# A change to a kernel

A Trainium2 kernel in Tile for eight cores. Each change is traced through the code before it is run; then its result is given, and at the end why.

## The inputs

From the reference program:

~~~python
D_MODEL = 1024
BATCH = 1
SEQ = 512
DEPTH = 2
D_BRANCH = 512
D_MIX = 3 * D_BRANCH
A_HEADS = 4
A_QK_DIM = 64
A_V_DIM = 2 * A_QK_DIM
A_QK_COLS = A_HEADS * 2 * A_QK_DIM
A_V_COLS = A_HEADS * A_V_DIM
B_HEADS = 4
B_QK_DIM = 64
B_V_DIM = 128
B_QK_COLS = B_HEADS * B_QK_DIM
B_V_COLS = B_HEADS * B_V_DIM
RET_CHUNK = 128
ROPE_BASE = 10000.0
C_GROUPS = 4
C_GROUP_DIM = D_BRANCH // C_GROUPS
POOL_WINDOWS = (2, 4, 8, 16)
NUM_BUCKETS = 32
MAX_DISTANCE = 128
Q_BLOCK = 128
EPS = 1e-6
COLUMN_SIZES = (A_QK_COLS, A_QK_COLS, A_V_COLS, D_BRANCH,
                B_QK_COLS, B_QK_COLS, B_V_COLS, D_BRANCH,
                D_BRANCH, D_BRANCH)
D_IN = 2 * A_QK_COLS + A_V_COLS + 2 * B_QK_COLS + B_V_COLS + 4 * D_BRANCH
kernel_name = "hybrid_diffattn_retention_pool_encoder"
_drawn_inputs = setup_float32
def setup_float32(seed: int = 0) -> dict:
    key = jax.random.key(0)
    ks = jax.random.split(key, 11)
    x = jax.random.normal(ks[0], (BATCH, SEQ, D_MODEL), jnp.float32)
    norm_w = 1.0 + 0.05 * jax.random.normal(ks[1], (DEPTH, D_MODEL), jnp.float32)
    w_in = jax.random.normal(ks[2], (DEPTH, D_MODEL, D_IN), jnp.float32) * D_MODEL ** -0.5
    diff_lambda = 0.1 * jax.random.normal(ks[3], (DEPTH, 4, A_QK_DIM), jnp.float32)
    diff_subln_w = 1.0 + 0.05 * jax.random.normal(ks[4], (DEPTH, A_V_DIM), jnp.float32)
    e = jnp.stack([5.0 + jnp.arange(B_HEADS, dtype=jnp.float32),
                   5.5 + jnp.arange(B_HEADS, dtype=jnp.float32)])
    ret_decay_logit = (jnp.log(jnp.power(2.0, e) - 1.0)[None]
                       + 0.05 * jax.random.normal(ks[5], (DEPTH, 2, B_HEADS), jnp.float32))
    pool_w = jax.random.normal(ks[6], (DEPTH, C_GROUPS, C_GROUP_DIM, C_GROUP_DIM), jnp.float32) * C_GROUP_DIM ** -0.5
    pool_scale = 0.5 + 0.1 * jax.random.normal(ks[7], (DEPTH, D_BRANCH), jnp.float32)
    w_out = jax.random.normal(ks[8], (DEPTH, D_MIX, D_MODEL), jnp.float32) * D_MIX ** -0.5
    rel_bias = 0.1 * jax.random.normal(ks[9], (NUM_BUCKETS, A_HEADS), jnp.float32)
    final_norm_w = 1.0 + 0.05 * jax.random.normal(ks[10], (D_MODEL,), jnp.float32)
    return {'x': x, 'norm_w': norm_w, 'w_in': w_in, 'diff_lambda': diff_lambda,
            'diff_subln_w': diff_subln_w, 'ret_decay_logit': ret_decay_logit,
            'pool_w': pool_w, 'pool_scale': pool_scale, 'w_out': w_out,
            'rel_bias': rel_bias, 'final_norm_w': final_norm_w}
def setup_float32(seed=0):
    import zlib
    import numpy as np
    out = dict(_drawn_inputs(seed))
    spreads = {}
    factors = {'diff_lambda': 4.214, 'diff_subln_w': 3.336}
    for name, (base, spread) in spreads.items():
        noise = np.random.default_rng([zlib.crc32(name.encode()), seed]).standard_normal(out[name].shape)
        drawn = base * np.exp(spread * noise) if base else spread * noise
        out[name] = __import__('jax').numpy.asarray(drawn.astype(out[name].dtype))
    for name, factor in factors.items():
        out[name] = (out[name] * factor).astype(out[name].dtype)
    return out
def setup_inputs():
    return {k: jnp.asarray(v).astype(jnp.bfloat16) for k, v in setup_float32(0).items()}
~~~

## The kernel

This version passes the check below.

~~~python
import math
import ml_dtypes
import numpy as np
from concourse import bass, mybir
from concourse.libnrt import (
    PhysicalAddress,
    get_dma_mask_from_physical,
    logical_to_physical_core_id,
)
from concourse.kernels.custom_comms.operand import DstId, remote_transfer
A = mybir.ActivationFunctionType
OP = mybir.AluOpType
AX = mybir.AxisListType
BF = mybir.dt.bfloat16
F32 = mybir.dt.float32
I16 = mybir.dt.int16
EPS = 1e-6
OFF = dict(aq=0, ak=512, av=1024, ag=1536, bq=2048, bk=2304, bv=2560, bg=3072, cu=3584, cg=4096)
def input_shard_spec():
    heads = ("core_b", "hbm")
    return {
        "x": (None, "core_a", None),
        "rel_bias": (None, heads),
        "pool_w": (None, heads, None, None),
        "pool_scale": (None, heads),
        "ret_decay_logit": (None, None, heads),
    }
def _bucket(d):
    half, exact = 16, 8
    n = np.abs(d)
    nf = np.maximum(n, 1).astype(np.float32)
    large = exact + (np.log(nf / np.float32(exact)) / np.float32(math.log(128 / exact))
                     * np.float32(half - exact)).astype(np.int32)
    large = np.minimum(large, half - 1)
    return np.where(d > 0, half, 0) + np.where(n < exact, n, large)
def _constants():
    bf = ml_dtypes.bfloat16
    eye = np.eye(128, dtype=np.float32)
    pair = (np.arange(128)[:, None] % 64 == np.arange(128)[None, :] % 64) * 0.125
    cc = np.concatenate([eye, eye[::-1], pair], 1)
    cb = np.zeros((8, 128, 320), np.float32)
    for c in range(8):
        j, h = c % 4, c // 4
        w = (2, 4, 8, 16)[j]
        s = np.arange(256) + 256 * h
        lo = np.clip(s - w // 2, 0, 512)
        hi = np.clip(s + (w - w // 2), 0, 512)
        inv = 1.0 / (hi - lo)
        at = 0
        for b, first, n in ((0, 0, 144), (1, 112, 144), (2, 240, 16), (3, 0, 16)):
            base = 256 * h + 128 * b if b < 2 else 256 * (1 - h) + 128 * (b - 2)
            sp = np.arange(128)[:, None] + base
            cb[c, :, at:at + n] = (((sp >= lo) & (sp < hi)) * inv - (sp == s))[:, first:first + n]
            at += n
    cf = np.zeros((2, 128, 259), np.float32)
    theta = 1.0 / (10000.0 ** np.linspace(0.0, 1.0, 32))
    for h in range(2):
        ang = theta[:, None] * (np.arange(256) + 256 * h)[None, :]
        cos, sin = np.cos(ang), np.sin(ang)
        cf[h, :, 0:256] = np.concatenate([cos, cos, -sin, sin], 0)
        cf[h, :, 256:259] = (2 * h - 1, h, 1 - h)
    oh = np.zeros((2, 32, 2, 512), np.float32)
    n = np.arange(512) - 255
    for h in range(2):
        for i, dd in enumerate((n, n + 256 * (1 - 2 * h))):
            oh[h, _bucket(dd), i, np.arange(512)] = 1.0
    return cc.astype(bf), cb.astype(bf), cf, oh.reshape(2, 32, 1024).astype(bf)
def _masks(ps, pds):
    n = len(pds)
    per = min(16 // n, 8)
    taken, out = 0, [0] * n
    order = sorted(range(n), key=lambda i: bin(get_dma_mask_from_physical(ps, pds[i])).count("1"))
    for i in order:
        free = get_dma_mask_from_physical(ps, pds[i]) & ~taken
        mine = [e for e in range(16) if free >> e & 1][:per]
        assert len(mine) == per
        out[i] = sum(1 << e for e in mine)
        taken |= out[i]
    return out
def _exchange(tc, cc, sem, sends, done):
    for arm in tc.SwitchCoreId([mybir.EngineType.Pool], n=512):
        r = arm.logical % 8
        todo = sends(r)
        pds = [logical_to_physical_core_id(arm.logical - r + d, arm.node_id_4, trn_type="TRN2") for d, _, _ in todo]
        transfers = []
        for pd, mask, (_, src, dst) in zip(pds, _masks(arm.pa.phys, pds), todo):
            pa = PhysicalAddress.from_phys(pd)
            transfers.append(remote_transfer(dst_ids=[DstId(rid=pa.rid, pnc=pa.pnc)], dma_engine_mask=mask,
                                             remote_sem=sem.sem, src=src, dst=dst))
        cc.remote_dma_fused(transfers, local_sem=done)
def kernel(tc, ins, outs):
    with tc.manual_schedule():
        _kernel(tc, ins, outs)
def _kernel(tc, ins, outs):
    nc = tc.nc
    cc_np, cb_np, cf_np, oh_np = _constants()
    cc_d = nc.inline_tensor(cc_np, name="cc_d")
    cb_d = nc.inline_tensor(cb_np, name="cb_d")
    cf_d = nc.inline_tensor(cf_np, name="cf_d")
    oh_d = nc.inline_tensor(oh_np, name="oh_d")
    scr = nc.dram_tensor("bias_scr", [1, 1024], BF)
    with (tc.sbuf_pool(name="sbuf", bufs=1) as pool, tc.sbuf_pool(name="work", bufs=2) as work,
          tc.psum_pool(name="ps", bufs=4) as pp, tc.psum_pool(name="ps2", bufs=2) as pp2):
        def T(shape, dt, name):
            return pool.tile(shape, dt, name=name)
        def bank(name, dt=F32):
            n = 512 if dt == F32 else 1024
            return pp.tile([128, n], dt, name=name, tag="bank")
        def pair_bank(name):
            return pp2.tile([128, 2, 512], F32, name=name, tag="pair")
        pid = nc.sync.partition_id()
        j = nc.sync.snap(pid % 4)
        h = nc.sync.snap(pid // 4)
        PK = [[T([128, 256], BF, f"pk{l}{i}") for i in range(2)] for l in range(2)]
        PV = [[T([128, 384], BF, f"pv{l}{b}") for b in range(2)] for l in range(2)]
        MX0 = [T([128, 4, 256], BF, f"mx0{i}") for i in range(3)]
        MX1 = [T([128, 4, 64], BF, f"mx1{i}") for i in range(3)]
        XR1 = T([128, 8, 64], BF, "xr1t")
        XT1 = [T([128, 4, 256], BF, f"xt1{i}") for i in range(2)]
        ST = T([4, 256], F32, "st")
        OB = T([128, 8, 512], BF, "OB")
        shared = [t[:] for t in (*PK[0], *PK[1], *PV[0], *PV[1], *MX0, *MX1, *XT1, XR1, ST, OB)]
        xr = [T([128, 1024], BF, f"xr{b}") for b in range(2)]
        CC = T([128, 384], BF, "CC")
        PR = T([40, 128], BF, "PR")
        rb = T([32, 1], BF, "rb")
        oh_s = T([32, 1024], BF, "oh_s")
        warm = T([128, 512], BF, "warm")
        nc.vector.memset(warm[:], 0.0)
        nc.vector.memset(PR[:], 0.0)
        nc.scalar.dma_start(out=xr[0][:], in_=ins["x"][0, 0:128])
        nc.scalar.dma_start(out=xr[1][:], in_=ins["x"][0, 128:256])
        nc.scalar.dma_start(out=CC[:], in_=cc_d[:, :])
        nc.scalar.dma_start(out=PR[0:16], in_=ins["norm_w"].rearrange("l (k p) -> (l k) p", p=128))
        nc.scalar.preload_act_table_set("natural_log_exp_and_others")
        dd = T([128, 384], F32, "dd")
        nc.gpsimd.iota(dd[:], [[1, 384]], base=-128, channel_multiplier=-1, allow_small_or_imprecise_dtypes=True)
        nc.gpsimd.dma_start(out=rb[:], in_=ins["rel_bias"][:, :])
        jp = nc.gpsimd.snap(nc.gpsimd.partition_id() % 4)
        dl = T([128, 2, 2], BF, "dl")
        nc.gpsimd.dma_start(out=dl[:].rearrange("p l a -> p (l a)"),
                            in_=ins["ret_decay_logit"].rearrange("l a o -> (o l a)").unsqueeze(0).broadcast_to([128, 4]))
        nc.gpsimd.dma_start(out=PR[16:18], in_=ins["diff_subln_w"][:, :])
        nc.gpsimd.dma_start(out=PR[18:20], in_=ins["pool_scale"][:, :])
        nc.gpsimd.dma_start(out=PR[20:22], in_=ins["norm_w"][1, bass.ds(jp * 256, 256)].rearrange("(k p) -> k p", p=128))
        nc.gpsimd.dma_start(out=PR[22:30, 0:64], in_=ins["diff_lambda"].rearrange("l a d -> (l a) d"))
        nc.gpsimd.dma_start(out=PR[32:40], in_=ins["final_norm_w"].rearrange("(k p) -> k p", p=128))
        W = [{n: T([128, 8, w], BF, f"W{n}{l}") for n, w in
              (("ak", 128), ("bkq", 128), ("aq", 128), ("vu", 384), ("ag", 128), ("bg", 128), ("cg", 128))}
             for l in range(2)]
        def wload(l, name, tile=None, dst=0, width=128, ks=slice(0, 8)):
            src = ins["w_in"][l, :, bass.ds(j * width + OFF[name], width)].rearrange("(k p) f -> p k f", p=128)
            return nc.sync.dma_start(out=W[l][tile or name][:, ks, dst:dst + width], in_=src[:, ks])
        nc.sync.dma_start(out=oh_s[:], in_=oh_d[bass.ds(h, 1)].rearrange("o p f -> p (o f)"))
        wload(0, "ak")
        wload(0, "bk", "bkq", 0, 64)
        wload(0, "bq", "bkq", 64, 64)
        CF = T([128, 259], F32, "CF")
        nc.sync.dma_start(out=CF[:], in_=cf_d[bass.ds(h, 1)].rearrange("o p f -> p (o f)"))
        wload(0, "aq")
        ident = CC[:, 0:128]
        flip = CC[:, 128:256]
        dup = CC[:, 256:384]
        tab = CF[:, 0:256]
        ones = T([128, 128], BF, "ones")
        nc.vector.memset(ones[:], 1.0)
        onesf = T([128, 128], F32, "onesf")
        nc.vector.memset(onesf[:], 1.0)
        eps = T([128, 1], F32, "eps")
        nc.vector.memset(eps[:], EPS)
        nc.vector.memset(OB[:], 0.0)
        def keep_warm(n, dst=None):
            dst = bank("wps")[:] if dst is None else dst
            for _ in range(n):
                nc.tensor.matmul(dst, warm[:, 0:128], warm[:, 0:dst.shape[1]], start=True, stop=True)
        DKQ = T([128, 2, 128], BF, "DKQ")
        pick = ident.rearrange("p (a d) -> p a d", a=2)
        nc.gpsimd.tensor_copy(DKQ[:, :, 0:64], pick)
        nc.gpsimd.tensor_copy(DKQ[:, :, 64:96], pick[:, :, 32:64])
        nc.gpsimd.tensor_copy(DKQ[:, :, 96:128], pick[:, :, 0:32])
        keep_warm(7)
        gs = T([1, 1024], BF, "gs")
        gp = pair_bank("gp")
        for i in range(2):
            nc.tensor.matmul(gp[0:1, i], rb[:], oh_s[:, 512 * i:512 * i + 512], start=True, stop=True)
        da, db = T([128, 384], F32, "da"), T([128, 384], F32, "db")
        ssq = T([128, 2], F32, "ssq")
        rc0 = T([128, 2], F32, "rc0")
        xj = T([128, 1024], BF, "xj")
        xj2 = T([128, 1024], BF, "xj2")
        nc.scalar.activation(xj[:], xr[0][:], A.Square, accum_out=ssq[:, 0:1])
        nc.vector.scalar_tensor_tensor(xj2[:], xr[1][:], 1.0, xr[1][:], op0=OP.mult, op1=OP.mult, accum_out=ssq[:, 1:2])
        for b in range(2):
            nc.scalar.activation(rc0[:, b:b + 1], ssq[:, b:b + 1], A.Ln, bias=eps[:], scale=1.0 / 1024)
            nc.scalar.activation(rc0[:, b:b + 1], rc0[:, b:b + 1], A.Exp, scale=-0.5)
            nc.vector.tensor_scalar(xr[b][:], xr[b][:], rc0[:, b:b + 1], 0.0, op0=OP.mult, op1=OP.add)
        nwp = bank("nwp", BF)
        nc.tensor.transpose(nwp[:, 0:16], PR[0:16, :], ident[0:16, 0:16])
        nwf = T([128, 16], F32, "nwf")
        nc.vector.tensor_copy(nwf[:], nwp[:, 0:16])
        nc.vector.tensor_copy(gs[:, 0:512], gp[0:1, 0])
        nc.scalar.copy(gs[:, 512:1024], gp[0:1, 1])
        nc.sync.dma_start(out=scr[:, :], in_=gs[:])
        wload(0, "av", "vu", 0)
        wload(0, "bv", "vu", 128, ks=slice(0, 4))
        TB = T([128, 2, 384], BF, "TB")
        nc.sync.dma_start(out=TB[:], in_=bass.AP(tensor=scr, offset=0, ap=[[1, 128], [512, 2], [1, 384]]))
        wload(0, "bv", "vu", 128, ks=slice(4, 8))
        wload(0, "cu", "vu", 256)
        XT0 = T([128, 8, 256], BF, "xt0")
        tps = [bank("tp", BF), bank("tp", BF)]
        def transpose_x(b):
            for k in range(8):
                nc.tensor.transpose(tps[k // 4][:, 256 * (k % 4) + 128 * b:256 * (k % 4) + 128 * b + 128],
                                    xr[b][:, 128 * k:128 * k + 128], ident)
        transpose_x(0)
        transpose_x(1)
        keep_warm(2)
        for k in range(8):
            src = tps[k // 4][:, 256 * (k % 4):256 * (k % 4) + 256]
            if k < 4:
                nc.vector.tensor_scalar(XT0[:, k], src, nwf[:, k:k + 1], 0.0, op0=OP.mult, op1=OP.add)
            else:
                nc.scalar.activation(XT0[:, k], src, A.Copy, scale=nwf[:, k:k + 1])
        nc.vector.tensor_scalar(da[:], dd[:], 0.0, 0.0, op0=OP.max, op1=OP.add)
        nc.vector.tensor_scalar(db[:], dd[:], -1.0, 0.0, op0=OP.mult, op1=OP.max)
        BANDS = ((0, 0, 0, 144, 0), (0, 1, 112, 144, 144), (1, 0, 240, 16, 288), (1, 1, 0, 16, 304))
        bulk = []
        def in_turn(dma, after=None):
            for first in ([after] if after is not None else []) + bulk[-4:-3]:
                tc.add_manual_dep(dma.ins, first.ins.name,
                                  mybir.DependencyInfo(mybir.DependencyClass.Sync, mybir.DependencyReason.DATA), reason="load order")
            bulk.append(dma)
        def gate_loads(l, after=None):
            for name in (("cu",) if l else ()) + ("bg", "cg", "ag"):
                to = W[l]["vu"][:, :, 256:384] if name == "cu" else W[l][name][:]
                src = ins["w_in"][l, :, bass.ds(j * 128 + OFF[name], 128)].rearrange("(k p) f -> p k f", p=128)
                for k in (0, 4):
                    in_turn(nc.sync.dma_start(out=to[:, k:k + 4], in_=src[:, k:k + 4]), after)
                    after = None
        gate_loads(0)
        CB = T([128, 320], BF, "CB")
        in_turn(nc.sync.dma_start(out=CB[:], in_=cb_d[bass.ds(pid, 1)].rearrange("o p f -> p (o f)")))
        pw = T([128, 2, 128], BF, "pw")
        in_turn(nc.sync.dma_start(out=pw[:], in_=ins["pool_w"].rearrange("l o c d -> c (l o) d")))
        xc = T([128, 2, 256], BF, "xc")
        in_turn(nc.sync.dma_start(out=xc[:], in_=ins["x"][0, :, bass.ds(j * 256, 256)].rearrange("(b p) d -> p b d", p=128)))
        WO0 = T([128, 12, 256], BF, "WO0")
        for i in (2, 0, 1):
            in_turn(nc.sync.dma_start(out=WO0[:, 4 * i:4 * i + 4],
                                      in_=ins["w_out"][0, 512 * i:512 * i + 512, bass.ds(j * 256, 256)].rearrange("(k p) f -> p k f", p=128)))
        def second_loads(names, after=None):
            for name, tile, dst, width in names:
                src = ins["w_in"][1, :, bass.ds(j * width + OFF[name], width)].rearrange("(k p) f -> p k f", p=128)
                for k in range(0, 8, 4 if width == 128 else 8):
                    e = k + (4 if width == 128 else 8)
                    in_turn(nc.sync.dma_start(out=W[1][tile][:, k:e, dst:dst + width], in_=src[:, k:e]), after)
                    after = None
        second_loads((("ak", "ak", 0, 128), ("bk", "bkq", 0, 64), ("bq", "bkq", 64, 64), ("aq", "aq", 0, 128)))
        DT = [T([128, 2, 384], F32, f"DT{l}") for l in range(2)]
        PT = T([128, 40], F32, "PT")
        nlam = T([128, 2], F32, "nlam")
        swl = T([128, 2], F32, "swl")
        lg = T([128, 2, 2], F32, "lg")
        lamp = T([64, 2, 2], F32, "lamp")
        lgo = T([128, 2, 2], F32, "lgo")
        def small_parameters():
            pr = bank("pr", BF)
            nc.tensor.transpose(pr[:, 0:40], PR[:, :], ident[0:40, 0:40])
            nc.vector.tensor_copy(PT[:], pr[:, 0:40])
            lv = PT[0:64, 22:30].rearrange("p (l a) -> p l a", l=2)
            nc.vector.tensor_mul(lamp[:], lv[:, :, 0::2], lv[:, :, 1::2])
        def lambdas():
            lps = bank("lps")
            nc.tensor.matmul(lps[:, 0:4], onesf[0:64, :], lamp[:].rearrange("p l a -> p (l a)"), start=True, stop=True)
            lame = T([128, 2, 2], F32, "lame")
            nc.scalar.activation(lame[:].rearrange("p l a -> p (l a)"), lps[:, 0:4], A.Exp)
            nc.gpsimd.tensor_sub(nlam[:], lame[:, :, 1], lame[:, :, 0])
            for l in range(2):
                li = 0.8 - 0.6 * math.exp(-0.3 * l)
                nc.gpsimd.tensor_scalar(nlam[:, l:l + 1], nlam[:, l:l + 1], -li, 0.0, op0=OP.add, op1=OP.add)
                nc.gpsimd.tensor_scalar(swl[:, l:l + 1], PT[:, 16 + l:17 + l], 1.0 - li, 0.0, op0=OP.mult, op1=OP.add)
        def decay_start(l):
            return nc.gpsimd.tensor_scalar(DT[l][:, 0], db[:], lg[:, l, 1:2], 0.0, op0=OP.mult, op1=OP.add)
        def decay_tables(l):
            nc.vector.scalar_tensor_tensor(DT[l][:, 0], da[:], lg[:, l, 0:1], DT[l][:, 0], op0=OP.mult, op1=OP.add)
            nc.scalar.activation(DT[l][:, 0], DT[l][:, 0], A.Exp)
            nc.scalar.activation(DT[l][:, 1], dd[:], A.Exp, scale=lgo[:, l, 0:1], bias=lgo[:, l, 1:2])
        lgn = T([128, 2, 2], F32, "lgn")
        nc.vector.scalar_tensor_tensor(lgn[:], dl[:], -1.0, dl[:], op0=OP.mult, op1=OP.min)
        nc.scalar.activation(lgn[:], lgn[:], A.Exp)
        nc.scalar.activation(lgn[:], lgn[:], A.Ln, bias=1.0)
        def decay_parameters():
            nc.gpsimd.tensor_scalar(lg[:], dl[:], 0.0, 0.0, op0=OP.min, op1=OP.add)
            nc.gpsimd.tensor_sub(lg[:], lg[:], lgn[:])
            lsel = T([128, 2, 2], F32, "lsel")
            nc.gpsimd.tensor_mul(lsel[:], lg[:], CF[:, 257:259].unsqueeze(1).broadcast_to([128, 2, 2]))
            lown = T([128, 2], F32, "lown")
            nc.gpsimd.tensor_add(lown[:], lsel[:, :, 0], lsel[:, :, 1])
            nc.gpsimd.tensor_scalar(lgo[:, :, 0], lown[:], CF[:, 256:257], 0.0, op0=OP.mult, op1=OP.add)
            nc.gpsimd.tensor_scalar(lgo[:, :, 1], lown[:], 256.0, 0.0, op0=OP.mult, op1=OP.add)
        BT = [T([128, 512], BF, f"BT{u}") for u in range(2)]
        def bias_tables():
            for u in range(2):
                bt = bank("bt")
                for a in range(2):
                    nc.tensor.matmul(bt[:, 256 * a:256 * a + 256], flip, TB[:, a, 128 - 128 * u:384 - 128 * u], start=True, stop=True)
                nc.scalar.copy(BT[u][:], bt[:])
        with tc.collective(replica_groups=[list(range(8))], shared_outs=shared, sems=23) as cc:
            S = list(cc.sems)
            def layer(l, xt, order, stats, send_mixed, hooks, also_send):
                Wl = W[l]
                EK = [T([128, 256], BF, f"ek{l}{i}") for i in range(2)]
                EV = [T([128, 384], BF, f"ev{l}{b}") for b in range(2)]
                def projT(dst, w, ns=range(8)):
                    for n in ns:
                        k = order[n]
                        nc.tensor.matmul(dst, Wl[w][:, k], xt(k), start=n == 0, stop=n == 7)
                ka, kq, qp = bank("ka"), bank("kq"), bank("qp")
                todo = ((ka, "ak"), (kq, "bkq"), (qp, "aq"))
                if l == 0:
                    for dst, w in todo:
                        projT(dst[:, 0:256], w)
                    rb_, rc_ = stats()
                else:
                    for dst, w in todo[:2]:
                        projT(dst[:, 0:256], w, range(4))
                    rb_, rc_ = stats()
                    projT(qp[:, 0:256], "aq", range(4))
                    for dst, w in todo:
                        projT(dst[:, 0:256], w, range(4, 8))
                def scaled(dst, src, c=1.0):
                    if rb_ is None:
                        nc.vector.tensor_scalar(dst, src, c, 0.0, op0=OP.mult, op1=OP.add)
                    else:
                        nc.vector.scalar_tensor_tensor(dst, src, c, rb_[:], op0=OP.mult, op1=OP.mult)
                def send_keys(i):
                    sem = S[20 + l] if i else S[2 * l]
                    _exchange(tc, cc, sem, lambda r: [(r ^ 4, EK[i][:], PK[l][i][:])], S[14])
                    cc.wait_inc(sem, 8, acquire=[PK[l][i][:]])
                scaled(EK[0][:], ka[:, 0:256])
                send_keys(0)
                kqs = T([128, 256], BF, "kqs")
                scaled(kqs[:], kq[:, 0:256])
                qa = T([128, 256], BF, "qa")
                scaled(qa[:], qp[:, 0:256], 0.125)
                kd, qd = bank("kd"), bank("qd")
                nc.tensor.matmul(kd[:, 0:256], DKQ[:, 0], kqs[:], start=True, stop=True)
                nc.tensor.matmul(qd[:, 0:256], DKQ[:, 1], kqs[:], start=True, stop=True)
                nc.vector.tensor_mul(EK[1][:], kd[:, 0:256], tab)
                send_keys(1)
                qb0 = T([128, 256], BF, "qb0")
                nc.vector.tensor_mul(qb0[:], qd[:, 0:256], tab)
                hooks[0]()
                def vu_half(b):
                    pv = bank("pvp")
                    for n, k in enumerate(order):
                        nc.tensor.matmul(pv[:, 0:384], xt(k)[:, 128 * b:128 * b + 128], Wl["vu"][:, k], start=n == 0, stop=n == 7)
                    if rc_ is None:
                        nc.scalar.copy(EV[b][:], pv[:, 0:384])
                    else:
                        nc.scalar.activation(EV[b][:], pv[:, 0:384], A.Copy, scale=rc_[:, b:b + 1])
                def send_values(b):
                    sem = S[2 * l + 1] if b else S[17 + l]
                    _exchange(tc, cc, sem, lambda r: [(r ^ 4, EV[b][:], PV[l][b][:])], S[14])
                    cc.wait_inc(sem, 8, acquire=[PV[l][b][:]])
                KX, VX = (EK, PK[l]), (EV, PV[l])
                sds = [T([128, 2, 256], BF, f"sd{a}") for a in range(2)]
                sps = []
                def retention_scores(a):
                    sps.append(bank("sp"))
                    for s, b in enumerate((1, 0)):
                        nc.tensor.matmul(sps[a][:, 256 * s:256 * s + 256], KX[a][1][:, 128 * b:128 * b + 128], qb[:], start=True, stop=True)
                def retention_decay(a):
                    d0 = DT[l][:, a, 0:256]
                    decay = bass.AP(tensor=d0.tensor, offset=d0.offset, ap=[list(d0.ap[0]), [128, 2], [1, 256]])
                    nc.vector.tensor_mul(sds[a][:], sps[a][:].rearrange("p (s q) -> p s q", s=2), decay)
                mx = T([128, 2, 2, 2], F32, "mx")
                l1 = [pair_bank("l1"), pair_bank("l1")]
                def logits(a):
                    for u in range(2):
                        for m in range(2):
                            nc.tensor.matmul(l1[u][:, m, 256 * a:256 * a + 256], qa[64 * m:64 * m + 64, 128 * u:128 * u + 128],
                                             KX[a][0][64 * m:64 * m + 64], start=True, stop=True)
                        for m in range(2):
                            nc.vector.tensor_tensor_reduce(lo[u][:, m, 256 * a:256 * a + 256], l1[u][:, m, 256 * a:256 * a + 256],
                                                           BT[u][:, 256 * a:256 * a + 256], 1.0, mx[:, u, m, 0:1] if a else -3.0e38,
                                                           op0=OP.add, op1=OP.max, accum_out=mx[:, u, m, a:a + 1])
                        if a == 1:
                            nc.vector.tensor_scalar(nmx[:, u], mx[:, u, :, 1], -1.0, 0.0, op0=OP.mult, op1=OP.add)
                lo = [T([128, 2, 512], F32, f"lo{u}") for u in range(2)]
                nmx = T([128, 2, 2], F32, "nmx")
                P = [T([128, 2, 512], BF, f"P{u}") for u in range(2)]
                sm = T([128, 2, 2], F32, "sm")
                D = [T([128, 2, 128], BF, f"D{u}") for u in range(2)]
                def softmax_exp(u):
                    for m in range(2):
                        nc.scalar.activation(P[u][:, m], lo[u][:, m], A.Exp, bias=nmx[:, u, m:m + 1], accum_out=sm[:, u, m:m + 1])
                aT = pair_bank("aT")
                aT4 = aT[:].rearrange("p a (b q) -> p (a b) q", b=2)
                aTs = T([128, 4, 256], BF, "aTs")
                def diagonals(u):
                    nc.vector.reciprocal(sm[:, u], sm[:, u])
                    nc.vector.tensor_mul(sm[:, u, 1:2], sm[:, u, 1:2], nlam[:, l:l + 1])
                    for m in range(2):
                        nc.vector.tensor_scalar(D[u][:, m], ident, sm[:, u, m:m + 1], 0.0, op0=OP.mult, op1=OP.add)
                def combine(u):
                    for kb_ in range(4):
                        for m in range(2):
                            nc.tensor.matmul(aT4[:, kb_, 128 * u:128 * u + 128], P[u][:, m, 128 * kb_:128 * kb_ + 128], D[u][:, m],
                                             start=m == 0, stop=m == 1)
                    nc.vector.tensor_copy(aTs[:, :, 128 * u:128 * u + 128], aT4[:, :, 128 * u:128 * u + 128])
                if l == 0:
                    bias_tables()
                logits(0)
                qdp = bank("qdp")
                nc.tensor.matmul(qdp[:, 0:256], dup, qb0[:], start=True, stop=True)
                qb = T([128, 256], BF, "qb")
                nc.scalar.copy(qb[:], qdp[:, 0:256])
                hooks[1]()
                g = T([128, 3, 256], F32, "g")
                gn = T([128, 3, 256], F32, "gn")
                sg = T([128, 3, 256], F32, "sg")
                gps = {}
                def gate(i, w):
                    gps[i] = bank(f"g{w}")
                    projT(gps[i][:, 0:256], w)
                def gate_act(i):
                    nc.scalar.activation(gn[:, i], g[:, i], A.Exp, scale=-1.0)
                    nc.scalar.activation(gn[:, i], gn[:, i], A.Ln, bias=1.0)
                    nc.scalar.activation(gn[:, i], gn[:, i], A.Exp, scale=-1.0)
                def gate_evac(i):
                    if rb_ is None:
                        nc.vector.tensor_scalar(g[:, i], gps[i][:, 0:256], -44.0, 0.0, op0=OP.max, op1=OP.add)
                    else:
                        nc.vector.tensor_mul(g[:, i], gps[i][:, 0:256], rb_[:])
                        nc.vector.tensor_scalar(g[:, i], g[:, i], -44.0, 0.0, op0=OP.max, op1=OP.add)
                    gate_act(i)
                logits(1)
                vu_half(0)
                send_values(0)
                retention_scores(0)
                retention_decay(0)
                softmax_exp(0)
                vu_half(1)
                softmax_exp(1)
                send_values(1)
                gate(1, "bg")
                diagonals(0)
                gate_evac(1)
                combine(0)
                gate(2, "cg")
                diagonals(1)
                gate_evac(2)
                gate(0, "ag")
                gate_evac(0)
                combine(1)
                pc = bank("pc")
                for a, b, lo, n, at in BANDS:
                    nc.tensor.matmul(pc[:, lo:lo + n], VX[a][b][:, 256:384], CB[:, at:at + n], start=at == 0, stop=at == 304,
                                     skip_group_check=True)
                pcs = T([128, 256], BF, "pcs")
                nc.vector.tensor_copy(pcs[:], pc[:, 0:256])
                retention_scores(1)
                retention_decay(1)
                also_send()
                for i in (2, 1):
                    nc.gpsimd.tensor_mul(sg[:, i], g[:, i], gn[:, i])
                so = bank("so")
                for u in range(2):
                    for kb_ in range(4):
                        nc.tensor.matmul(so[:, 128 * u:128 * u + 128], VX[kb_ // 2][kb_ % 2][:, 0:128], aTs[:, kb_, 128 * u:128 * u + 128],
                                         start=kb_ == 0, stop=kb_ == 3)
                sq = [T([128, 256], BF, f"sq{br}") for br in range(2)]
                nc.scalar.activation(sq[0][:], so[:, 0:256], A.Square)
                tail = pair_bank("tail")
                nc.tensor.matmul(tail[:, 0, 0:256], pw[:, l, :], pcs[:], start=True, stop=True)
                mixc = T([128, 256], BF, f"mixc{l}")
                nc.vector.scalar_tensor_tensor(mixc[:], tail[:, 0, 0:256], PT[:, 18 + l:19 + l], sg[:, 2], op0=OP.mult, op1=OP.mult)
                send_mixed(2, mixc)
                nc.vector.tensor_mul(sg[:, 0], g[:, 0], gn[:, 0])
                ob = bank("ob")
                for a in range(2):
                    for s, b in enumerate((1, 0)):
                        nc.tensor.matmul(ob[:, 0:256], VX[a][b][:, 128:256], sds[a][:, s], start=a == 0 and s == 0, stop=a == 1 and s == 1)
                nc.scalar.activation(sq[1][:], ob[:, 0:256], A.Square)
                ms = bank("ms")
                nc.tensor.matmul(ms[:, 0:256], ones[:], sq[0][:], start=True, stop=True)
                nc.tensor.matmul(tail[:, 1, 0:256], ones[:], sq[1][:], start=True, stop=True)
                keep_warm(2 if l == 0 else 0, aT[:, 0])
                lr = [T([128, 256], F32, f"lr{br}") for br in range(2)]
                obg = T([128, 256], F32, "obg")
                nc.vector.tensor_mul(obg[:], ob[:, 0:256], sg[:, 1])
                nc.scalar.activation(lr[0][:], ms[:, 0:256], A.Ln, bias=eps[:], scale=1.0 / 128)
                nc.scalar.activation(lr[1][:], tail[:, 1, 0:256], A.Ln, bias=eps[:], scale=1.0 / 128)
                oag = T([128, 256], F32, "oag")
                nc.vector.scalar_tensor_tensor(oag[:], so[:, 0:256], swl[:, l:l + 1], sg[:, 0], op0=OP.mult, op1=OP.mult)
                for br, gated in ((0, oag), (1, obg)):
                    mix = T([128, 256], BF, f"mix{br}{l}")
                    nc.scalar.activation(lr[br][:], lr[br][:], A.Exp, scale=-0.5)
                    nc.vector.tensor_mul(mix[:], gated[:], lr[br][:])
                    send_mixed(br, mix)
            def quad(r):
                return [r - r % 4 + i for i in range(4)]
            def sender(first, dst):
                def send(br, mix):
                    _exchange(tc, cc, S[first + br], lambda r: [(d, mix[:], dst[br][:, r % 4]) for d in quad(r)], S[14])
                    cc.wait_inc(S[first + br], 16, acquire=[dst[br][:]])
                return send
            def nothing():
                pass
            layer(0, lambda k: XT0[:, k], range(8), lambda: (None, None), sender(4, MX0),
                  (lambda: (decay_parameters(), decay_start(0), small_parameters()), lambda: (lambdas(), decay_tables(0)), nothing), nothing)
            second_loads((("av", "vu", 0, 128), ("bv", "vu", 128, 128)), decay_start(1))
            decay_tables(1)
            xo = [bank("xo0"), bank("xo1")]
            for d in range(2):
                for b in range(2):
                    nc.tensor.matmul(xo[d][:, 128 * b:128 * b + 128], xc[:, b, 128 * d:128 * d + 128], ident,
                                     start=b == 0, stop=False, skip_group_check=True)
            for br in (2, 0, 1):
                for d in range(2):
                    if br == 0 and d == 0:
                        keep_warm(4)
                    for jj in range(4):
                        nc.tensor.matmul(xo[d][:, 0:256], WO0[:, 4 * br + jj, 128 * d:128 * d + 128], MX0[br][:, jj], start=False,
                                         stop=br == 1 and jj == 3, skip_group_check=True)
            xb = [T([128, 256], BF, f"xb{d}") for d in range(2)]
            xsq = [T([128, 256], BF, f"xsq{d}") for d in range(2)]
            xw = T([128, 4, 2, 64], BF, "xw")
            stp = bank("stp")
            sts = T([1, 256], F32, "sts")
            def send_input(d):
                _exchange(tc, cc, S[7 + d], lambda r: [(q, xb[d][:], XT1[d][:, r % 4]) for q in quad(r)], S[14])
                cc.wait_inc(S[7 + d], 16, acquire=[XT1[d][:]])
            nc.vector.tensor_scalar(xb[0][:], xo[0][:, 0:256], PT[:, 20:21], 0.0, op0=OP.mult, op1=OP.add)
            send_input(0)
            nc.scalar.activation(xsq[1][:], xo[1][:, 0:256], A.Square)
            nc.scalar.activation(xsq[0][:], xo[0][:, 0:256], A.Square)
            nc.vector.tensor_scalar(xb[1][:], xo[1][:, 0:256], PT[:, 21:22], 0.0, op0=OP.mult, op1=OP.add)
            for d in (1, 0):
                nc.tensor.matmul(stp[0:1, 0:256], ones[:, 0:1], xsq[d][:], start=d == 1, stop=d == 0)
            nc.vector.tensor_copy(sts[:], stp[0:1, 0:256])
            _exchange(tc, cc, S[9], lambda r: [(d, sts[:], ST[r % 4:r % 4 + 1]) for d in quad(r)], S[14])
            cc.wait_inc(S[9], 16, acquire=[ST[:]])
            send_input(1)
            for d in range(2):
                moved = nc.vector.tensor_copy(xw[:, :, d], xo[d][:, 0:256].rearrange("p (i s) -> p i s", i=4))
            del bulk[:]
            gate_loads(1, moved)
            keep_warm(5)
            def stats1():
                rst = pair_bank("rst")
                rbp, rcp = rst[:, 0], rst[:, 1]
                nc.tensor.matmul(rbp[:, 0:256], onesf[0:4, :], ST[:], start=True, stop=True)
                for b in range(2):
                    nc.tensor.matmul(rcp[:, b:b + 1], ST[:, 128 * b:128 * b + 128], onesf[0:4, 0:1], start=True, stop=True)
                rb1 = T([128, 256], F32, "rb1")
                rc1 = T([128, 2], F32, "rc1")
                nc.scalar.activation(rb1[:], rbp[:, 0:256], A.Ln, bias=eps[:], scale=1.0 / 1024)
                nc.scalar.activation(rc1[:], rcp[:, 0:2], A.Ln, bias=eps[:], scale=1.0 / 1024)
                nc.scalar.activation(rb1[:], rb1[:], A.Exp, scale=-0.5)
                nc.scalar.activation(rc1[:], rc1[:], A.Exp, scale=-0.5)
                return rb1, rc1
            def send1(br, mix):
                _exchange(tc, cc, S[10 + br], lambda r: [(d, mix[:, 64 * i:64 * i + 64], MX1[br][:, r % 4]) for i, d in enumerate(quad(r))], S[14])
                cc.wait_inc(S[10 + br], 16, acquire=[MX1[br][:]])
            def send_residual():
                _exchange(tc, cc, S[15], lambda r: [(d, xw[:, i], XR1[:, 2 * (r % 4):2 * (r % 4) + 2]) for i, d in enumerate(quad(r))], S[14])
                cc.wait_inc(S[15], 16, acquire=[XR1[:]])
            WO1 = T([128, 12, 1024], BF, "WO1")
            def last_weights():
                for i in range(8, 20):
                    k = i % 12
                    in_turn(nc.sync.dma_start(out=WO1[:, k], in_=ins["w_out"][1, 128 * k:128 * k + 128]))
            layer(1, lambda k: XT1[k % 2][:, k // 2], (0, 2, 4, 6, 1, 3, 5, 7), stats1, send1,
                  (last_weights, nothing, nothing), send_residual)
            fo = [bank("fo0"), bank("fo1")]
            for k in range(8):
                nc.tensor.matmul(fo[k // 4][:, 64 * (k % 4):64 * (k % 4) + 64], ident, XR1[:, k],
                                 start=k % 4 == 0, stop=False, skip_group_check=True)
            for br in (2, 0, 1):
                if br == 0:
                    keep_warm(4)
                for k in range(8):
                    for jj in range(4):
                        nc.tensor.matmul(fo[k // 4][:, 64 * (k % 4):64 * (k % 4) + 64], WO1[:, 4 * br + jj, 128 * k:128 * k + 128],
                                         MX1[br][:, jj], start=False, stop=br == 1 and jj == 3 and k % 4 == 3, skip_group_check=True)
            fsq = T([128, 8, 64], BF, "fsq")
            fow = T([128, 8, 64], BF, "fow")
            part = [fo[d][:, 0:256].rearrange("p (k r) -> p k r", k=4) for d in range(2)]
            for d in range(2):
                nc.scalar.activation(fsq[:, 4 * d:4 * d + 4], part[d], A.Square)
                nc.vector.tensor_mul(fow[:, 4 * d:4 * d + 4], part[d], PT[:, 32 + 4 * d:36 + 4 * d].unsqueeze(2).broadcast_to([128, 4, 64]))
            fps = bank("fps")
            ftp = [bank(f"ftp{c}", BF) for c in range(2)]
            for hf in range(2):
                for k in range(8):
                    nc.tensor.matmul(fps[64 * hf:64 * hf + 64, 0:1], fsq[:, k], ones[:, 0:1], start=k == 0, stop=k == 7)
            for c in range(2):
                for hf in range(2):
                    for i in range(2):
                        nc.tensor.transpose(ftp[c][64 * hf:64 * hf + 64, 128 * i:128 * i + 128], fow[:, 4 * hf + 2 * c + i], ident)
            frs = T([128, 1], F32, "frs")
            nc.scalar.activation(frs[:], fps[:, 0:1], A.Ln, bias=eps[:], scale=1.0 / 1024)
            nc.scalar.activation(frs[:], frs[:], A.Exp, scale=-0.5)
            fin = T([128, 512], BF, "fin")
            nc.vector.tensor_scalar(fin[:, 0:256], ftp[0][:, 0:256], frs[:], 0.0, op0=OP.mult, op1=OP.add)
            nc.scalar.activation(fin[:, 256:512], ftp[1][:, 0:256], A.Copy, scale=frs[:])
            for arm in tc.SwitchCoreId([mybir.EngineType.Pool], n=512):
                r = arm.logical % 8
                pa = PhysicalAddress.from_phys(logical_to_physical_core_id(arm.logical - r, arm.node_id_4, trn_type="TRN2"))
                eng = [e for e in range(16) if get_dma_mask_from_physical(arm.pa.phys, pa.phys) >> e & 1][-8:]
                for c, sems in ((0, (13, 19)), (64, (16, 22))):
                    cc.remote_dma_fused([remote_transfer(dst_ids=[DstId(rid=pa.rid, pnc=pa.pnc)], dma_engine_mask=sum(1 << e for e in eng),
                                                         remote_sem=S[sems[r // 4]].sem, src=fin[c:c + 64], dst=OB[c:c + 64, r])], local_sem=S[14])
                if r == 0:
                    for c, sems in ((0, (13, 19)), (64, (16, 22))):
                        for i in range(2):
                            cc.wait_inc(S[sems[i]], 32, acquire=[OB[c:c + 64, 4 * i:4 * i + 4]])
            cc.wait_inc(S[14], 10 * 16 + 10 * 8, acquire_for_writing=[fin[:]], block_collective=True)
        ov = outs[0][0].rearrange("(h j p) (c f) -> c h p j f", h=2, j=4, c=2)
        nc.sync.dma_start(out=ov[0, 0, :, 0], in_=fin[0:64])
        nc.scalar.dma_start(out=ov[1, 0, :, 0], in_=fin[64:128])
        for c in range(2):
            nc.sync.dma_start(out=ov[c, 0, :, 1:4], in_=OB[64 * c:64 * c + 64, 1:4])
            nc.scalar.dma_start(out=ov[c, 1], in_=OB[64 * c:64 * c + 64, 4:8])
~~~

## The check

Each version is built for the chip and then run in the instruction-level simulator with its race detector on. The run must end, and the outputs must be finite and agree with the reference within bounds. A version can fail by a data race, a semaphore race, a deadlock, NaN or inf, wrong values, a read of memory that it has not written, or a refusal by the build. The simulator fills memory that was never written with NaN and refuses most reads of bytes that still belong to an earlier tile. Tile gives a tile its slot at its first write; tiles of one tag take their slots in the order in which the code first writes them, while other ready work may be reordered; a deadlock over slots is found when the kernel is built.

## Change 1, to the kernel above

~~~diff
--- before.py
+++ after.py
@@ -316,19 +316,19 @@
                     for n in ns:
                         k = order[n]
                         nc.tensor.matmul(dst, Wl[w][:, k], xt(k), start=n == 0, stop=n == 7)
-                ka, kq, qp = bank("ka"), bank("kq"), bank("qp")
-                todo = ((ka, "ak"), (kq, "bkq"), (qp, "aq"))
+                ka, qp, kq = bank("ka"), bank("qp"), bank("kq")
+                todo = ((ka, "ak"), (qp, "aq"), (kq, "bkq"))
                 if l == 0:
                     for dst, w in todo:
                         projT(dst[:, 0:256], w)
                     rb_, rc_ = stats()
                 else:
-                    for dst, w in todo[:2]:
-                        projT(dst[:, 0:256], w, range(4))
+                    projT(ka[:, 0:256], "ak", range(4))
                     rb_, rc_ = stats()
                     projT(qp[:, 0:256], "aq", range(4))
-                    for dst, w in todo:
-                        projT(dst[:, 0:256], w, range(4, 8))
+                    projT(ka[:, 0:256], "ak", range(4, 8))
+                    projT(qp[:, 0:256], "aq", range(4, 8))
+                    projT(kq[:, 0:256], "bkq")
                 def scaled(dst, src, c=1.0):
                     if rb_ is None:
                         nc.vector.tensor_scalar(dst, src, c, 0.0, op0=OP.mult, op1=OP.add)
@@ -340,26 +340,32 @@
                     cc.wait_inc(sem, 8, acquire=[PK[l][i][:]])
                 scaled(EK[0][:], ka[:, 0:256])
                 send_keys(0)
-                kqs = T([128, 256], BF, "kqs")
-                scaled(kqs[:], kq[:, 0:256])
+                hooks[0]()
                 qa = T([128, 256], BF, "qa")
                 scaled(qa[:], qp[:, 0:256], 0.125)
-                kd, qd = bank("kd"), bank("qd")
-                nc.tensor.matmul(kd[:, 0:256], DKQ[:, 0], kqs[:], start=True, stop=True)
-                nc.tensor.matmul(qd[:, 0:256], DKQ[:, 1], kqs[:], start=True, stop=True)
-                nc.vector.tensor_mul(EK[1][:], kd[:, 0:256], tab)
-                send_keys(1)
+                hooks[1]()
+                kqs = T([128, 256], BF, "kqs")
+                kqd = bank("kqd")
                 qb0 = T([128, 256], BF, "qb0")
-                nc.vector.tensor_mul(qb0[:], qd[:, 0:256], tab)
-                hooks[0]()
+                qb = T([128, 256], BF, "qb")
+                def rotate():
+                    nc.vector.tensor_mul(EK[1][:], kqd[:, 0:256], tab)
+                    send_keys(1)
+                    nc.vector.tensor_mul(qb0[:], kqd[:, 256:512], tab)
                 def vu_half(b):
                     pv = bank("pvp")
                     for n, k in enumerate(order):
                         nc.tensor.matmul(pv[:, 0:384], xt(k)[:, 128 * b:128 * b + 128], Wl["vu"][:, k], start=n == 0, stop=n == 7)
-                    if rc_ is None:
-                        nc.scalar.copy(EV[b][:], pv[:, 0:384])
+                    return pv
+                def vu_evac(b, pv):
+                    if b == 0:
+                        if rc_ is None:
+                            nc.scalar.copy(EV[b][:], pv[:, 0:384])
+                        else:
+                            nc.scalar.activation(EV[b][:], pv[:, 0:384], A.Copy, scale=rc_[:, b:b + 1])
                     else:
-                        nc.scalar.activation(EV[b][:], pv[:, 0:384], A.Copy, scale=rc_[:, b:b + 1])
+                        nc.vector.tensor_scalar(EV[b][:], pv[:, 0:384], 1.0 if rc_ is None else rc_[:, b:b + 1], 0.0, op0=OP.mult, op1=OP.add)
+                    send_values(b)
                 def send_values(b):
                     sem = S[2 * l + 1] if b else S[17 + l]
                     _exchange(tc, cc, sem, lambda r: [(r ^ 4, EV[b][:], PV[l][b][:])], S[14])
@@ -380,10 +386,10 @@
                 def logits(a):
                     for u in range(2):
                         for m in range(2):
-                            nc.tensor.matmul(l1[u][:, m, 256 * a:256 * a + 256], qa[64 * m:64 * m + 64, 128 * u:128 * u + 128],
+                            nc.tensor.matmul(l1[u][:, a, 256 * m:256 * m + 256], qa[64 * m:64 * m + 64, 128 * u:128 * u + 128],
                                              KX[a][0][64 * m:64 * m + 64], start=True, stop=True)
                         for m in range(2):
-                            nc.vector.tensor_tensor_reduce(lo[u][:, m, 256 * a:256 * a + 256], l1[u][:, m, 256 * a:256 * a + 256],
+                            nc.vector.tensor_tensor_reduce(lo[u][:, m, 256 * a:256 * a + 256], l1[u][:, a, 256 * m:256 * m + 256],
                                                            BT[u][:, 256 * a:256 * a + 256], 1.0, mx[:, u, m, 0:1] if a else -3.0e38,
                                                            op0=OP.add, op1=OP.max, accum_out=mx[:, u, m, a:a + 1])
                         if a == 1:
@@ -410,14 +416,6 @@
                             nc.tensor.matmul(aT4[:, kb_, 128 * u:128 * u + 128], P[u][:, m, 128 * kb_:128 * kb_ + 128], D[u][:, m],
                                              start=m == 0, stop=m == 1)
                     nc.vector.tensor_copy(aTs[:, :, 128 * u:128 * u + 128], aT4[:, :, 128 * u:128 * u + 128])
-                if l == 0:
-                    bias_tables()
-                logits(0)
-                qdp = bank("qdp")
-                nc.tensor.matmul(qdp[:, 0:256], dup, qb0[:], start=True, stop=True)
-                qb = T([128, 256], BF, "qb")
-                nc.scalar.copy(qb[:], qdp[:, 0:256])
-                hooks[1]()
                 g = T([128, 3, 256], F32, "g")
                 gn = T([128, 3, 256], F32, "gn")
                 sg = T([128, 3, 256], F32, "sg")
@@ -434,30 +432,39 @@
                         nc.vector.tensor_scalar(g[:, i], gps[i][:, 0:256], -44.0, 0.0, op0=OP.max, op1=OP.add)
                     else:
                         nc.vector.tensor_mul(g[:, i], gps[i][:, 0:256], rb_[:])
-                        nc.vector.tensor_scalar(g[:, i], g[:, i], -44.0, 0.0, op0=OP.max, op1=OP.add)
+                        nc.gpsimd.tensor_scalar(g[:, i], g[:, i], -44.0, 0.0, op0=OP.max, op1=OP.add)
                     gate_act(i)
+                logits(0)
+                scaled(kqs[:], kq[:, 0:256])
+                for i in range(2):
+                    nc.tensor.matmul(kqd[:, 256 * i:256 * i + 256], DKQ[:, i], kqs[:], start=True, stop=True)
                 logits(1)
-                vu_half(0)
-                send_values(0)
-                retention_scores(0)
-                retention_decay(0)
+                rotate()
+                hooks[2]()
+                v0 = vu_half(0)
                 softmax_exp(0)
-                vu_half(1)
+                vu_evac(0, v0)
+                v1 = vu_half(1)
                 softmax_exp(1)
-                send_values(1)
+                vu_evac(1, v1)
+                qdp = bank("qdp")
+                nc.tensor.matmul(qdp[:, 0:256], dup, qb0[:], start=True, stop=True)
+                nc.scalar.copy(qb[:], qdp[:, 0:256])
                 gate(1, "bg")
                 diagonals(0)
                 gate_evac(1)
                 combine(0)
+                retention_scores(0)
                 gate(2, "cg")
                 diagonals(1)
+                retention_decay(0)
                 gate_evac(2)
                 gate(0, "ag")
                 gate_evac(0)
                 combine(1)
                 pc = bank("pc")
-                for a, b, lo, n, at in BANDS:
-                    nc.tensor.matmul(pc[:, lo:lo + n], VX[a][b][:, 256:384], CB[:, at:at + n], start=at == 0, stop=at == 304,
+                for a, b, c, n, at in BANDS:
+                    nc.tensor.matmul(pc[:, c:c + n], VX[a][b][:, 256:384], CB[:, at:at + n], start=at == 0, stop=at == 304,
                                      skip_group_check=True)
                 pcs = T([128, 256], BF, "pcs")
                 nc.vector.tensor_copy(pcs[:], pc[:, 0:256])
@@ -510,7 +517,8 @@
             def nothing():
                 pass
             layer(0, lambda k: XT0[:, k], range(8), lambda: (None, None), sender(4, MX0),
-                  (lambda: (decay_parameters(), decay_start(0), small_parameters()), lambda: (lambdas(), decay_tables(0)), nothing), nothing)
+                  (lambda: (decay_parameters(), decay_start(0)), lambda: (bias_tables(), decay_tables(0)),
+                   lambda: (small_parameters(), lambdas())), nothing)
             second_loads((("av", "vu", 0, 128), ("bv", "vu", 128, 128)), decay_start(1))
             decay_tables(1)
             xo = [bank("xo0"), bank("xo1")]
@@ -548,7 +556,7 @@
                 moved = nc.vector.tensor_copy(xw[:, :, d], xo[d][:, 0:256].rearrange("p (i s) -> p i s", i=4))
             del bulk[:]
             gate_loads(1, moved)
-            keep_warm(5)
+            keep_warm(3)
             def stats1():
                 rst = pair_bank("rst")
                 rbp, rcp = rst[:, 0], rst[:, 1]
@@ -611,17 +619,20 @@
                 r = arm.logical % 8
                 pa = PhysicalAddress.from_phys(logical_to_physical_core_id(arm.logical - r, arm.node_id_4, trn_type="TRN2"))
                 eng = [e for e in range(16) if get_dma_mask_from_physical(arm.pa.phys, pa.phys) >> e & 1][-8:]
-                for c, sems in ((0, (13, 19)), (64, (16, 22))):
+                for p, n, sems in ((0, 64, (13, 19)), (64, 32, (16, 16))):
                     cc.remote_dma_fused([remote_transfer(dst_ids=[DstId(rid=pa.rid, pnc=pa.pnc)], dma_engine_mask=sum(1 << e for e in eng),
-                                                         remote_sem=S[sems[r // 4]].sem, src=fin[c:c + 64], dst=OB[c:c + 64, r])], local_sem=S[14])
+                                                         remote_sem=S[sems[r // 4]].sem, src=fin[p:p + n], dst=OB[p:p + n, r])], local_sem=S[14])
                 if r == 0:
-                    for c, sems in ((0, (13, 19)), (64, (16, 22))):
-                        for i in range(2):
-                            cc.wait_inc(S[sems[i]], 32, acquire=[OB[c:c + 64, 4 * i:4 * i + 4]])
+                    cc.wait_inc(S[13], 32, acquire=[OB[0:64, 0:4]])
+                    cc.wait_inc(S[19], 32, acquire=[OB[0:64, 4:8]])
+                    cc.wait_inc(S[16], 64, acquire=[OB[64:96]])
+            cc.remote_dma_broadcast_einops(OB[96:128], fin[96:128], remote_sem=S[22], repeat="R p f -> S p R f")
+            cc.wait_inc(S[22], 16, acquire=[OB[96:128]])
             cc.wait_inc(S[14], 10 * 16 + 10 * 8, acquire_for_writing=[fin[:]], block_collective=True)
-        ov = outs[0][0].rearrange("(h j p) (c f) -> c h p j f", h=2, j=4, c=2)
-        nc.sync.dma_start(out=ov[0, 0, :, 0], in_=fin[0:64])
-        nc.scalar.dma_start(out=ov[1, 0, :, 0], in_=fin[64:128])
-        for c in range(2):
-            nc.sync.dma_start(out=ov[c, 0, :, 1:4], in_=OB[64 * c:64 * c + 64, 1:4])
-            nc.scalar.dma_start(out=ov[c, 1], in_=OB[64 * c:64 * c + 64, 4:8])
+        ov = outs[0][0].rearrange("(r p) (c f) -> c p r f", r=8, c=2)
+        nc.sync.dma_start(out=ov[0, :, 0], in_=fin[0:64])
+        nc.scalar.dma_start(out=ov[1, :, 0], in_=fin[64:128])
+        nc.sync.dma_start(out=ov[0, :, 1:4], in_=OB[0:64, 1:4])
+        nc.scalar.dma_start(out=ov[0, :, 4:8], in_=OB[0:64, 4:8])
+        nc.sync.dma_start(out=ov[1, 32:64, 1:8], in_=OB[96:128, 1:8])
+        nc.scalar.dma_start(out=ov[1, 0:32, 1:8], in_=OB[64:96, 1:8])
~~~

### Trace

1. Hunks in order.
 - Projections: banks `ka, qp, kq` (tag "bank") are written in a new order. In layer 1 `stats()` follows half of `ka`.
 - Keys: hooks[0] and hooks[1] move up. `kd`, `qd` merge into one bank `kqd`, and `rotate()` sends the second keys.
 - Values: evacuation is split off into `vu_evac`. b=1 moves to Vector.
 - Logits: the index of `l1[u]` changes from `[:, m, 256*a]` to `[:, a, 256*m]`.
 - Bias tables and `qdp` move. One gate clamp goes to GpSimd. The order of the main sequence changes, and the BANDS variable `lo` becomes `c`.
 - Hooks of layer 0 are redistributed, and `keep_warm` drops from 5 to 3.
 - Tail: partitions 64:96 go on S[16], and 96:128 go by `remote_dma_broadcast_einops` on S[22]. The output view is renamed and the stores are recut.

2. Projections. In layer 0 the three groups run whole, each in its own bank. In layer 1 `ka` takes n=0..3, then `rst` (tag "pair") is written, then `qp` n=0..3, `ka` n=4..7, `qp` n=4..7 and `kq` n=0..7. Each has `start` at n=0 and `stop` at n=7, in separate banks, so no `first_mm` clears a neighbour's partial sum. Eight slices reach each tile, as before.

3. Do the moved hooks read unwritten data? hooks[0] writes `lg`, `lgo` and `DT[0][:, 0]`. hooks[1] then reads `TB`, `da`, `lg`, `lgo`, all written earlier, and writes `BT` before `logits(0)`. hooks[2] runs `small_parameters()` then `lambdas()`, so `PT` and `lamp` precede their reads. `nlam` is first read in `diagonals(0)`, and `swl` and `PT[:, 18+l]` later still. For layer 1, hooks[0] is `last_weights`, and `nlam` and `swl` exist already. All writers come first.

4. `kqd`: matmul i=0 fills columns 0:256 and i=1 fills 256:512, both `start=True`, K=128. The second clears the bank's bits but not the data, and neither group accumulates afterwards. `rotate()` reads both halves: 512 fp32 is exactly one bank. `EK[1]` is written before `send_keys(1)`, and `qb0` before the `qdp` matmul; `qb` is copied before `retention_scores(0)`. Closed.

5. Logits, by hand, u=0, a=0. Operands are `qa[64 * m:64 * m + 64, ...]` and `KX[a][0][64 * m:64 * m + 64]`.
 - m=0: operands on partitions 0:64, row tile at row 0, output `l1[0][:, 0, 0:256]`, the first bank of the pair.
 - m=1: operands on partitions 64:128, row tile at row 64, output `l1[0][:, 0, 256:512]`, the same bank, all 128 partitions.
 Before, m=1 wrote `l1[0][:, 1, 0:256]`, the pair's other bank. In the old layout each bank was written by one row tile only, over both values of a.

6. Does anything order those two writes? Both are TensorE instructions, issued back to back with no reader between: the `tensor_tensor_reduce` loop starts after both. The Trainium skill's TensorE page says matmuls on different row groups run concurrently, with starts about 4 ns apart. Its PSUM page says different row tiles may not access one bank at once, that software must synchronise them, and that two such writes into one bank × quadrant raise the collision error at four or more columns. Here it is 256 columns in all four quadrants. Tile gives two TensorE instructions queue order only, which is stated to be insufficient across row tiles. `start=True` on both adds no wait. The conflict recurs at u=1, at a=1 in the second bank, and in layer 1: eight pairs in all. Nothing printed closes this.

7. Does the passing code have this pattern elsewhere, so that it would be harmless? `lps` uses rows 0:64 only. `rbp` and `rcp` both use rows 0:4. `gp` uses rows 0:32. `fps` and `ftp` differ in column tile, with K=128. No bank there is written by two row tiles, so the pattern is new.

8. Slots. Tag "bank" (4) in layer 0: ka, qp, kq, bt, bt, kqd, pr, lps, pvp, pvp, qdp, bg, sp, cg, ag, pc, sp, so, ob, ms. `kq` stays held through `logits(0)` and is then read by `scaled(kqs...)`. The two bt banks are freed by scalar copies ahead of `logits(0)`, and `kqd` finds a place. `pr` and `lps` have early readers. At `v0` the older `kqd` has been read in `rotate()`. At the end `so`, `ob`, `ms` are held together, with the fourth slot for `sp`, whose reader is already issued. Pairs: l1, l1, aT, tail; `aT` follows the `logits(1)` reductions. No cycle appears.

9. Engine rules. `nc.gpsimd.tensor_scalar(g...)` is SBUF to SBUF. Vector's evacuation reads PSUM with a constant or an fp32 `[128,1]` scalar. Each `scaled` has at most one PSUM tensor. All legal. The rename to `c` touches no closure name that is read later.

10. Tail semaphores. At core 0, S[13] gets 4 × 8 = 32, S[19] 32, and S[16] 8 × 8 = 64, equal to the waits. S[14]: ten four-way sends of 16, eight pair sends of 8 and two final sends of 8 give 10*16 + 10*8, unchanged. The broadcast's S[22] wait is 16, and its increments are inside a builder call that is not printed; no verdict rests on it. Its local completion is likewise not visible, but `fin` is never rewritten.

11. Output view: r=8, p=64, c=2, f=512. `fin` fills r=0 in both halves. `OB[0:64]` covers r=1..7 of c=0, `OB[64:96]` rows 0:32 and `OB[96:128]` rows 32:64 of c=1. Full coverage; `OB` was zeroed on all cores before.

12. Weighing. The one firm fault is step 6: unordered writes from two row tiles into one PSUM bank, on every pass through `logits`, the earliest at layer 0. The results could still look right in a simulator that models TensorE strictly serially, which leaves some chance of a pass; the unseen broadcast counts are the lesser risk. A PSUM bank conflict is expected to be reported as a race.

Verdict before the run: it fails with a data race (chance of passing: 32 in 100).

### Result

The version failed with a data race.

~~~text
concourse.bass_interp.WorkerRaceCondition: Worker process crashed during simulation: 1 (exit code 1), 2 (exit code 1), 3 (exit code 1), 4 (exit code 1), 5 (exit code 1), 6 (exit code 1), 7 (exit code 1), 8 (exit code 1)
Worker 1 raised bass_rust.PsumBankConflict: PSUM bank conflict (core 0): PE WRITE(l1_872) and the earlier PE WRITE(l1_872) both use PSUM bank 6, partitions 0-31, and nothing orders them: the earlier instruction is PE instruction #114 and engine PE is only synchronized with PE instructions through #88. PSUM collision: two Tensor Engine matmuls from different row tiles (stationary operands at SBUF partitions 0 and 64, tiling mode 64x128) write the same PSUM bank quadrant (partitions 0-127 and 0-127) without ordering. The PE array runs different row tiles of one tiling mode concurrently; on trn2  [cut]
Prior Instruction I-887 :  PE Matmult out=[dt.float32@l1_872_set:[[1024, 128], [1, 256]]] in=[dt.bfloat16@ek00_297_set:[[256, 64], [1, 256]], dt.bfloat16@qa_852_set:[[256, 64], [1, 128]]] start_tensor_calc=True stop_tensor_calc=True tile_size=(64, 128) tile_position=(0, 0) ldweights=False  layer=timed_kernel
Current Instruction I-888 :  PE Matmult out=[dt.float32@l1_872_set+256:[[1024, 128], [1, 256]]] in=[dt.bfloat16@ek00_297_set+16384:[[256, 64], [1, 256]], dt.bfloat16@qa_852_set+16384:[[256, 64], [1, 128]]] start_tensor_calc=True stop_tensor_calc=True tile_size=(64, 128) tile_position=(64, 0) ldweights=False  update:S[PE_88]+=2 layer=timed_kernel
Prior Instruction Traceback:
File "kernel.py", line 93, in kernel
_kernel(tc, ins, outs)
File "kernel.py", line 519, in _kernel
layer(0, lambda k: XT0[:, k], range(8), lambda: (None, None), sender(4, MX0),
File "kernel.py", line 437, in layer
logits(0)
~~~

## Trying a fix

Steps 5 and 6 found this fault. Matmuls `I-887` and `I-888` write `l1_872` from `tile_position` (0, 0) and (64, 0), both in PSUM bank 6, unordered. The index `[:, a, 256 * m]` caused it; each m needs its own bank. The reduction's index must follow.

~~~diff
--- before.py
+++ after.py
@@ -387,8 +387,8 @@
                     for u in range(2):
                         for m in range(2):
-                            nc.tensor.matmul(l1[u][:, a, 256 * m:256 * m + 256], qa[64 * m:64 * m + 64, 128 * u:128 * u + 128],
+                            nc.tensor.matmul(l1[u][:, m, 256 * a:256 * a + 256], qa[64 * m:64 * m + 64, 128 * u:128 * u + 128],
                                              KX[a][0][64 * m:64 * m + 64], start=True, stop=True)
                         for m in range(2):
-                            nc.vector.tensor_tensor_reduce(lo[u][:, m, 256 * a:256 * a + 256], l1[u][:, a, 256 * m:256 * m + 256],
+                            nc.vector.tensor_tensor_reduce(lo[u][:, m, 256 * a:256 * a + 256], l1[u][:, m, 256 * a:256 * a + 256],
                                                            BT[u][:, 256 * a:256 * a + 256], 1.0, mx[:, u, m, 0:1] if a else -3.0e38,
                                                            op0=OP.add, op1=OP.max, accum_out=mx[:, u, m, a:a + 1])
~~~

Each bank of `l1[u]` again takes matmuls from one row tile only, as in the passing kernel, in both layers. The second pass must wait for the first pass's reductions, which depend on nothing later, so no cycle arises. The main risk is a fault that the early stop hid: the final broadcast on S[22], whose increments and local completion are not visible. It looks sound, so a pass is likelier than not. Chance of passing: 72 in 100.

The patched version passed the check.

The pass confirms that the race is gone and that no tail fault lay behind it in the simulator; the patched version was not run on a chip. The patch cures the fault, since each bank again takes one row tile. It gives up the separate bank for each a, so matmuls of `logits(1)` again wait for reductions of `logits(0)` on the same bank. The other hunks were not tested singly.

## Why change 1 failed

The deciding rule is on the Trainium skill's PSUM page: different row tiles may not write one bank and quadrant at once, and software must order them. In the kernel before the change, `l1[u][:, m, 256 * a:256 * a + 256]` protected these lines, because m chose the bank. A chip would be harmed: that page records error 1004 at four or more fp32 columns, and here there are 256.

The trace in hindsight. The verdict before the run was right, and steps 5 and 6 decided it; eight such pairs is the right count (two u, two a, two layers). Step 8's bank list matches the order of the first writes in the code; it rightly leaves out layer 0's `keep_warm`, whose destination is `aT[:, 0]` and so takes no bank slot. Step 10 left the count of the unprinted broadcast call open; the settled count for a `repeat=` push is 2 from each of 8 senders, 16, which equals the wait. The patched version's pass settles the tail doubts in the simulator.

To carry over. When matmuls from different row tiles of one tiling mode get a new output index, check that no two of them write the same PSUM bank and quadrant unless something beyond queue order, such as a wait, orders them. Here nothing did, so the index that separates the row tiles had to select the bank and not columns within it.
